# PSUM bank assignment and start-up ordering around the first projection pair, and residual and merge adds moved to accumulating DMAs

A Trainium2 kernel in Tile, reviewed for correctness before it was run.

## The reference

~~~python
import jax, jax.numpy as jnp
from jax import lax
import numpy as np
D_MODEL = 1024
BATCH = 1
SEQ = 1024
DEPTH = 1
CHUNK = 64
CONV_WIDTH = D_MODEL
CONV_GROUPS = 16
CONV_K = 3
LRU_WIDTH = D_MODEL
LRU_HEADS = 16
LRU_HEAD_DIM = LRU_WIDTH // LRU_HEADS
LRU_CONV_K = 4
LRU_C = 8.0
D_FF = ((-(-8 * D_MODEL // 3)) + 255) // 256 * 256
RMS_EPS = 1e-6
IN_WIDTHS = (CONV_WIDTH, CONV_WIDTH, CONV_WIDTH, LRU_WIDTH, LRU_WIDTH, D_MODEL, D_MODEL)
IN_TOTAL = sum(IN_WIDTHS)
SPLIT_POINTS = tuple(int(v) for v in np.cumsum(IN_WIDTHS)[:-1])
kernel_name = "hybrid_shortconv_rglru_gated_merge"
def rmsnorm(x, g):
    xf = x.astype(jnp.float32)
    var = jnp.mean(xf * xf, axis=-1, keepdims=True)
    return (xf * lax.rsqrt(var + RMS_EPS) * g.astype(jnp.float32)).astype(x.dtype)
def causal_depthwise_conv(x, w, b=None):
    K = w.shape[0]
    S = x.shape[1]
    xp = jnp.pad(x, ((0, 0), (K - 1, 0), (0, 0)))
    y = xp[:, 0:S] * w[0]
    for k in range(1, K):
        y = y + xp[:, k:k + S] * w[k]
    if b is not None:
        y = y + b
    return y
def rg_lru(x, w_a, b_a, w_x, b_x, lam):
    Bsz, S, W = x.shape
    f32 = jnp.float32
    xf = x.astype(f32)
    xh = xf.reshape(Bsz, S, LRU_HEADS, LRU_HEAD_DIM)
    r = jax.nn.sigmoid(jnp.einsum('bshd,hde->bshe', xh, w_a.astype(f32)).reshape(Bsz, S, W) + b_a.astype(f32))
    i = jax.nn.sigmoid(jnp.einsum('bshd,hde->bshe', xh, w_x.astype(f32)).reshape(Bsz, S, W) + b_x.astype(f32))
    log_a = -LRU_C * r * jax.nn.softplus(-lam.astype(f32))
    a = jnp.exp(log_a)
    b = jnp.sqrt(-jnp.expm1(2.0 * log_a)) * (i * xf)
    n_chunks = S // CHUNK
    a_c = a.reshape(Bsz, n_chunks, CHUNK, W)
    b_c = b.reshape(Bsz, n_chunks, CHUNK, W)
    def combine(left, right):
        a_l, b_l = left
        a_r, b_r = right
        return a_l * a_r, a_r * b_l + b_r
    a_cum, h_loc = lax.associative_scan(combine, (a_c, b_c), axis=2)
    def step(h_prev, inp):
        a_cum_k, h_loc_k = inp
        h = h_loc_k + a_cum_k * h_prev[:, None, :]
        return h[:, -1], h
    h0 = jnp.zeros((Bsz, W), f32)
    _, hs = lax.scan(step, h0, (jnp.moveaxis(a_cum, 1, 0), jnp.moveaxis(h_loc, 1, 0)))
    return jnp.moveaxis(hs, 0, 1).reshape(Bsz, S, W).astype(x.dtype)
def setup_inputs(seed: int = 0) -> dict:
    key = jax.random.key(seed)
    ks = jax.random.split(key, 24)
    f32 = jnp.float32
    nrm = lambda k, shape, fan_in: jax.random.normal(k, shape, f32) * (fan_in ** -0.5)
    x = jax.random.normal(ks[0], (BATCH, SEQ, D_MODEL), f32)
    ln1_g = 1.0 + 0.02 * jax.random.normal(ks[1], (DEPTH, D_MODEL), f32)
    w_in = nrm(ks[2], (DEPTH, D_MODEL, IN_TOTAL), D_MODEL)
    conv_a_w = nrm(ks[3], (DEPTH, CONV_K, CONV_WIDTH), CONV_K)
    conv_b_w = nrm(ks[4], (DEPTH, LRU_CONV_K, LRU_WIDTH), LRU_CONV_K)
    conv_b_b = 0.02 * jax.random.normal(ks[5], (DEPTH, LRU_WIDTH), f32)
    lru_wa = nrm(ks[6], (DEPTH, LRU_HEADS, LRU_HEAD_DIM, LRU_HEAD_DIM), LRU_HEAD_DIM)
    lru_ba = 0.02 * jax.random.normal(ks[7], (DEPTH, LRU_WIDTH), f32)
    lru_wx = nrm(ks[8], (DEPTH, LRU_HEADS, LRU_HEAD_DIM, LRU_HEAD_DIM), LRU_HEAD_DIM)
    lru_bx = 0.02 * jax.random.normal(ks[9], (DEPTH, LRU_WIDTH), f32)
    u = jax.random.uniform(ks[10], (DEPTH, LRU_WIDTH), f32, 0.9, 0.999)
    s = u ** (1.0 / LRU_C)
    lru_lambda = jnp.log(s) - jnp.log1p(-s)
    w_out_a = nrm(ks[11], (DEPTH, CONV_WIDTH, D_MODEL), CONV_WIDTH)
    w_out_b = nrm(ks[12], (DEPTH, LRU_WIDTH, D_MODEL), LRU_WIDTH)
    gate_bias = 0.02 * jax.random.normal(ks[13], (DEPTH, 2, D_MODEL), f32)
    w_o = nrm(ks[14], (DEPTH, D_MODEL, D_MODEL), D_MODEL)
    ln2_g = 1.0 + 0.02 * jax.random.normal(ks[15], (DEPTH, D_MODEL), f32)
    w_ffn_gate = nrm(ks[16], (DEPTH, D_MODEL, D_FF), D_MODEL)
    w_ffn_up = nrm(ks[17], (DEPTH, D_MODEL, D_FF), D_MODEL)
    w_ffn_down = nrm(ks[18], (DEPTH, D_FF, D_MODEL), D_FF)
    final_g = 1.0 + 0.02 * jax.random.normal(ks[19], (D_MODEL,), f32)
    return {"x": x, "ln1_g": ln1_g, "w_in": w_in, "conv_a_w": conv_a_w,
            "conv_b_w": conv_b_w, "conv_b_b": conv_b_b, "lru_wa": lru_wa,
            "lru_ba": lru_ba, "lru_wx": lru_wx, "lru_bx": lru_bx,
            "lru_lambda": lru_lambda, "w_out_a": w_out_a, "w_out_b": w_out_b,
            "gate_bias": gate_bias, "w_o": w_o, "ln2_g": ln2_g,
            "w_ffn_gate": w_ffn_gate, "w_ffn_up": w_ffn_up,
            "w_ffn_down": w_ffn_down, "final_g": final_g}
def reference(x, ln1_g, w_in, conv_a_w, conv_b_w, conv_b_b, lru_wa, lru_ba,
              lru_wx, lru_bx, lru_lambda, w_out_a, w_out_b, gate_bias, w_o,
              ln2_g, w_ffn_gate, w_ffn_up, w_ffn_down, final_g):
    for l in range(DEPTH):
        h = rmsnorm(x, ln1_g[l])
        proj = h @ w_in[l]
        b_a, c_a, x_a, x_b, g_b, gate_a_logit, gate_b_logit = jnp.split(proj, SPLIT_POINTS, axis=-1)
        y_a = b_a * causal_depthwise_conv(c_a * x_a, conv_a_w[l])
        u_b = causal_depthwise_conv(x_b, conv_b_w[l], conv_b_b[l])
        y_b = rg_lru(u_b, lru_wa[l], lru_ba[l], lru_wx[l], lru_bx[l], lru_lambda[l])
        y_b = y_b * jax.nn.gelu(g_b)
        merged = (jax.nn.sigmoid(gate_a_logit + gate_bias[l, 0]) * (y_a @ w_out_a[l])
                  + jax.nn.sigmoid(gate_b_logit + gate_bias[l, 1]) * (y_b @ w_out_b[l]))
        x = x + merged @ w_o[l]
        h = rmsnorm(x, ln2_g[l])
        x = x + (jax.nn.silu(h @ w_ffn_gate[l]) * (h @ w_ffn_up[l])) @ w_ffn_down[l]
    return rmsnorm(x, final_g)
_drawn_inputs = setup_inputs
def setup_inputs(seed=0):
    import zlib
    import numpy as np
    out = dict(_drawn_inputs(seed))
    spreads = {}
    factors = {'ln1_g': 2.743,
     'lru_ba': 59.662,
     'lru_bx': 54.703,
     'gate_bias': 8.0,
     'ln2_g': 12.072,
     'final_g': 8.047,
     'conv_b_b': 4.791}
    for name, (base, spread) in spreads.items():
        noise = np.random.default_rng([zlib.crc32(name.encode()), seed]).standard_normal(out[name].shape)
        drawn = base * np.exp(spread * noise) if base else spread * noise
        out[name] = __import__('jax').numpy.asarray(drawn.astype(out[name].dtype))
    for name, factor in factors.items():
        out[name] = (out[name] * factor).astype(out[name].dtype)
    return out
~~~

## The kernel before

This version passed the check below.

~~~python
from collections import deque
from contextlib import ExitStack
import concourse.bass as bass
import concourse.tile as tile
from concourse import mybir
from concourse._compat import with_exitstack
F32 = mybir.dt.float32
F32R = mybir.dt.float32r
AF = mybir.ActivationFunctionType
ALU = mybir.AluOpType
P = 128
T = 1024
D = 1024
KT = D // P
HN = 512
H0, H1 = slice(0, HN), slice(HN, T)
NFF = 22
EPS = 1e-6
NF, NW, NRAW, NSUM, NS, NT = 28, 6, 6, 3, 5, 10
LEAD = 5
GROUPS = ((0, 3), (3, 3), (6, 3))
LAST = 18
PIECES = ((0, 512), (512, 256), (768, 256))
V_CA, V_CB, V_CBB, V_BA, V_BX, V_LAM = 0, 24, 56, 64, 72, 80
V_GA, V_GB, V_G1, V_G2, V_GF = 88, 96, 104, 112, 120
NV = 128
PRODS = {
    "P1": ("A11", "B11", "a", True),
    "P5": ("S1", "T1", "c", True),
    "P6": ("S2", "T2", "b", False),
    "P2": ("A12", "B21", "a", False),
    "P7": ("S3", "T3", "b", False),
    "P4": ("A22", "T4", "b", False),
    "P3": ("S4", "B22", "c", False),
}
FORMS = ("B11", "T1", "T2", "B21", "T3", "T4", "B22")
@with_exitstack
def trunk(ctx: ExitStack, tc: tile.TileContext, xT, w_first, w_std, w_more, w_in, w_ob, w_oa, w_o, w_gu, wd0, wd1, wd2, w_dl,
          lru, vec, out):
    nc = tc.nc
    cp = ctx.enter_context(tc.tile_pool(name="cp", bufs=1))
    sb = ctx.enter_context(tc.tile_pool(name="sb", bufs=1))
    dr = ctx.enter_context(tc.tile_pool(name="dr", bufs=1, space=bass.MemoryType.DRAM))
    pp = ctx.enter_context(tc.tile_pool(name="pp", bufs=2, space=bass.MemoryType.PSUM))
    cnt = [0]
    def nm(s):
        cnt[0] += 1
        return f"{s}{cnt[0]}"
    def form(s):
        return sb.tile([P, 2, HN], F32R, tag="f", name=nm(s), bufs=NF)
    def wide(s, dt=F32):
        return sb.tile([P, T], dt, tag="f", name=nm(s), bufs=NF)
    def wtile(s):
        return sb.tile([P, 2, HN], F32R, tag="w", name=nm(s), bufs=NW)
    def raw_t(s):
        return sb.tile([P, HN], F32, tag="raw", name=nm(s), bufs=NRAW)
    def sum_t(s, dt=F32):
        return sb.tile([P, HN], dt, tag="sum", name=nm(s), bufs=NSUM)
    pool = {"s": tc.tile_pool(name="lp", bufs=1)}
    pool["now"] = pool["s"].__enter__()
    def second_pool():
        tick(1000)
        pool["s"].__exit__(None, None, None)
        pool["now"] = ctx.enter_context(tc.tile_pool(name="vp", bufs=1))
        pool["late"] = True
    def half(s, dt=F32):
        if "late" in pool:
            return sum_t(s, dt)
        return pool["now"].tile([P, HN], dt, tag="s", name=nm(s), bufs=NS)
    def late_t(s):
        return pool["now"].tile([P, T], F32, tag="v", name=nm(s), bufs=2)
    def tt(s):
        return sb.tile([P, T], F32, tag="t", name=nm(s), bufs=NT)
    def bank(tag):
        return pp.tile([P, HN], F32, tag=tag, name=nm("ps" + tag), bufs=2)
    sc = cp.tile([P, NV], F32, name="sc")
    nc.gpsimd.dma_start(sc, vec)
    ones_r = cp.tile([P, P], F32R, name="ones_r")
    nc.vector.memset(ones_r.bitcast(F32), 1.0)
    epst = cp.tile([P, 1], F32, name="epst")
    nc.vector.memset(epst, EPS)
    def col(base, c):
        return sc[:, base + c : base + c + 1]
    def split(src, hi, lo):
        nc.scalar.activation(hi, src, AF.Copy)
        nc.vector.tensor_sub(lo, src, hi.bitcast(F32))
    def split_w(src, s, n=HN):
        w = wtile(s)
        split(src, w[:, 0, :n], w[:, 1, :n])
        return w
    def mm(o, l, r, start, stop):
        nc.tensor.matmul(o, lhsT=l, rhs=r, start=start, stop=stop, skip_group_check=True)
    def sum_split(S, banks, tile_of):
        for h, b in zip((H0, H1), banks):
            hi, lo = tile_of("shi"), tile_of("slo")
            split(S[:, h], hi, lo)
            for i, s in enumerate((lo, hi)):
                mm(b, ones_r, s, i == 0, i == 1)
    def rstd(pst, R, v, y):
        n = pst.shape[-1]
        if n > 256:
            nc.scalar.activation(y, pst, AF.Ln, scale=1.0 / D, bias=epst[:, 0:1])
            nc.scalar.activation(y, y, AF.Exp, scale=-0.5)
        else:
            nc.scalar.activation(y, pst, AF.Sqrt, scale=1.0 / D, bias=epst[:, 0:1])
        nc.vector.tensor_scalar(v, pst, 1.0 / D, EPS, op0=ALU.mult, op1=ALU.add)
        if n <= 256:
            nc.vector.reciprocal(y, y)
        nc.vector.tensor_mul(v, v, y)
        nc.vector.scalar_tensor_tensor(v, v, -0.5, y, op0=ALU.mult, op1=ALU.mult)
        nc.vector.scalar_tensor_tensor(R, v, 1.5, y, op0=ALU.add, op1=ALU.mult)
    def form_steps(y, F, qs):
        def keep(n, q, src):
            f = form(n.lower())
            split(src, f[:, 0, :], f[:, 1, :])
            F[n][q] = f
        def b11(q):
            a, b = y[2 * q], y[2 * q + 1]
            keep("B11", q, a[:, H0])
            nc.vector.tensor_sub(a[:, H0], a[:, H0], a[:, H1])
        def b21(q):
            a, b = y[2 * q], y[2 * q + 1]
            keep("B21", q, b[:, H0])
            nc.vector.tensor_sub(b[:, H0], b[:, H0], a[:, H0])
        def t2(q):
            a, b = y[2 * q], y[2 * q + 1]
            nc.vector.tensor_add(a[:, H0], b[:, H1], a[:, H0])
            keep("T2", q, a[:, H0])
        def t1(q):
            keep("T1", q, y[2 * q][:, H0])
        def t3(q):
            a, b = y[2 * q], y[2 * q + 1]
            nc.vector.tensor_sub(a[:, H1], a[:, H1], b[:, H1])
            keep("T3", q, a[:, H1])
        def t4(q):
            keep("T4", q, y[2 * q + 1][:, H0])
        def b22(q):
            keep("B22", q, y[2 * q + 1][:, H1])
        return [[lambda q=q, f=f: f(q) for q in qs] for f in (b11, t1, t2, b21, t3, t4, b22)]
    seq = []
    class Pair:
        def __init__(self, w, F, nk, ev, c11=None):
            self.w, self.F, self.nk, self.ev, self.c11 = w, F, nk, ev, c11
            self.wf = {}
            self.raw = None
            self.classic = self.lone = False
            self.banks = {}
            self.before, self.after = {}, {}
    def add_stage(pairs, late=False):
        for i, p in enumerate(pairs):
            plist.append(p)
            full = [(p, x, 0, p.nk) for x in ("P1", "P5", "P6", "P2", "P7")]
            prev = add_stage.prev
            end = [] if prev is None else [(prev, x, 0, prev.nk) for x in ("P4", "P3")]
            if late and i < 2:
                p.classic, p.lone = True, i == 0
                part = [(p, x, 0, p.nk - 1) for x in ("P1", "P5", "P6")]
                if i == 0:
                    seq.extend(part[:2] + end[:1] + part[2:] + end[1:])
                else:
                    seq.extend(part)
                    for o in pairs[:2]:
                        seq.extend((o, x, o.nk - 1, o.nk) for x in ("P1", "P5", "P6"))
                    a, b = ([(o, x, 0, o.nk) for x in ("P2", "P7")] for o in pairs[:2])
                    seq.extend(a + b[:1] + end + b[1:])
            elif end:
                seq.extend(full[:2] + end[:1] + full[2:3] + end[1:] + full[3:])
            else:
                seq.extend(full)
            add_stage.prev = p
    add_stage.prev = None
    plist = []
    def end_stages():
        seq.extend((add_stage.prev, x, 0, add_stage.prev.nk) for x in ("P4", "P3"))
    def load_w(p):
        if p.raw is not None:
            return
        p.raw, p.sums = {}, {}
        order = ("A11", "A21", "A22", "A12") if p.lone else ("A11", "A22", "A21", "A12")
        for n in order:
            i = ("A11", "A12", "A21", "A22").index(n)
            p.raw[n] = raw_t("raw")
            nc.sync.dma_start(p.raw[n][:, : p.nk * P], p.w[:, i].rearrange("p k m -> p (k m)"))
    def left_form(p, x):
        n = PRODS[x][0]
        if n in p.wf:
            return
        c = p.nk * P
        load_w(p)
        if n == "A11" and p is not plist[-1]:
            load_w(plist[plist.index(p) + 1])
        r, s = p.raw, p.sums
        def add(t, a, b, n=n):
            nc.vector.tensor_add(t[:, :c], a[:, :c], b[:, :c])
            s[n] = t
        if n == "S1":
            add(sum_t("s"), r["A21"], r["A22"])
        if n == "S2":
            add(s["S1"], s["S1"], r["A11"])
        if n == "S4":
            add(s["S2"], s["S2"], r["A12"])
        if n == ("S2" if p.lone else "S3"):
            add(sum_t("s"), r["A11"], r["A21"], "S3")
        p.wf[n] = split_w((s[n] if n in s else r[n])[:, :c], "w" + n.lower(), c)
    bg = deque()
    def tick(n=1):
        for _ in range(n):
            if bg:
                bg.popleft()()
    def product(p, x, k0, k1):
        wn, bn, tag, opens = PRODS[x]
        if tag not in p.banks:
            p.banks[tag] = bank(tag)
        b, w = p.banks[tag], p.wf[wn]
        for k in range(k0, k1):
            f = p.F[bn][k]
            for n, (i, j) in enumerate(((1, 0), (0, 1), (0, 0))):
                mm(b, w[:, i, k * P : (k + 1) * P], f[:, j, :],
                   (opens or p.classic and x == "P6") and k == 0 and n == 0, k == p.nk - 1 and n == 2)
    def evacuate(p, x):
        b = p.banks
        if x == "P1":
            p.t = tt("ca"), tt("cb")
            if p.classic:
                nc.scalar.activation(p.t[1][:, H0], b["a"], AF.Copy)
            else:
                b["b"] = bank("b")
                nc.scalar.activation(b["b"], b["a"], AF.Copy, scale=-1.0)
        t0, t1 = p.t
        if x == "P5" and not p.classic:
            nc.scalar.activation(t1[:, H1], b["c"], AF.Copy)
        if x == "P6":
            if p.classic:
                nc.vector.tensor_sub(t0[:, H1], b["b"], t1[:, H0])
            else:
                nc.scalar.activation(t0[:, H1], b["b"], AF.Copy)
        if x == "P2":
            if p.c11:
                p.c11(0, t0[:, H0], b["a"])
            else:
                nc.scalar.activation(t0[:, H0], b["a"], AF.Copy)
        if x == "P7":
            if p.classic:
                nc.vector.tensor_sub(t1[:, H1], b["b"], t1[:, H0])
                nc.vector.tensor_sub(t1[:, H1], t1[:, H1], b["c"])
            else:
                nc.vector.tensor_sub(t1[:, H1], b["b"], t1[:, H1])
        if x == "P4":
            if p.classic:
                nc.vector.tensor_sub(t1[:, H0], b["b"], t1[:, H0])
            elif p.c11:
                p.c11(1, t1[:, H0], b["b"])
            else:
                nc.scalar.activation(t1[:, H0], b["b"], AF.Copy)
        if x == "P3":
            nc.vector.tensor_sub(t0[:, H1], b["c"], t0[:, H1])
            p.ev(t0, t1)
    def new_forms(nk=4):
        return {n: [None] * nk for n in FORMS}
    def at_last(pair, y, F, qs):
        early = 2 if len(qs) < len(F["B11"]) else 4
        for i, group in enumerate(form_steps(y, F, qs)):
            x = ("P5", "P5", "P2" if early == 2 else "P6", "P2", "P7", "P4", "P3")[i]
            if i < 2:
                group, rest = group[:early], group[early:]
                pair.after.setdefault("P2", []).extend(rest)
            pair.after.setdefault(x, []).extend(group)
    dsa = [dr.tile([P, T], F32, name=f"dsa{c}") for c in range(KT)]
    dsb = [dr.tile([P, T], F32, name=f"dsb{c}") for c in range(KT)]
    dya = [dr.tile([P, T], F32, name=f"dya{c}") for c in range(KT)]
    dyb = [dr.tile([P, T], F32, name=f"dyb{c}") for c in range(KT)]
    dmb = [dr.tile([P, T], F32, name=f"dmb{c}") for c in range(KT)]
    dx2 = [dr.tile([P, T], F32, name=f"dx2{c}") for c in range(KT)]
    dmi = [dr.tile([P, T], F32, name=f"dmi{c}") for c in range(NFF)]
    lam = sc[:, V_LAM : V_LAM + 8]
    sp = cp.tile([P, 8], F32, name="sp")
    e1 = cp.tile([P, 8], F32, name="e1")
    e2 = cp.tile([P, 8], F32, name="e2")
    e3 = cp.tile([P, 8], F32, name="e3")
    cpos = cp.tile([P, 8], F32, name="cpos")
    cneg = cp.tile([P, 8], F32, name="cneg")
    def softplus():
        nc.scalar.activation(e1, lam, AF.Abs)
        nc.scalar.activation(e1, e1, AF.Exp, scale=-1.0)
        nc.gpsimd.tensor_scalar(e2, e1, 2.0, None, op0=ALU.add)
        nc.vector.reciprocal(e2, e2)
        nc.gpsimd.tensor_mul(e1, e1, e2)
        nc.gpsimd.tensor_mul(e2, e1, e1)
        nc.gpsimd.tensor_scalar(e3, e2, 2.0 / 17, 2.0 / 15, op0=ALU.mult, op1=ALU.add)
        for d in (13, 11, 9, 7, 5, 3, 1):
            nc.gpsimd.tensor_mul(e3, e3, e2)
            nc.gpsimd.tensor_scalar(e3, e3, 2.0 / d, None, op0=ALU.add)
        nc.gpsimd.tensor_mul(e3, e3, e1)
        nc.gpsimd.tensor_scalar(sp, lam, -1.0, 0.0, op0=ALU.mult, op1=ALU.max)
        nc.gpsimd.tensor_add(sp, sp, e3)
        nc.gpsimd.tensor_scalar(cpos, sp, 8.0, None, op0=ALU.mult)
        nc.gpsimd.tensor_scalar(cneg, sp, -8.0, None, op0=ALU.mult)
    def conv_taps(u, src, base, nk, which=None):
        for k in which or range(nk - 1):
            sh = nk - 1 - k
            nc.vector.scalar_tensor_tensor(
                u[:, sh:], src[:, : T - sh], base(k), u[:, sh:], op0=ALU.mult, op1=ALU.add
            )
    hs = [None] * KT
    def lru_steps(c, xb):
        st = {}
        def conv():
            u = tt("u")
            st["u"] = u
            nc.scalar.activation(u, xb, AF.Identity, scale=col(V_CB + 24, c), bias=col(V_CBB, c))
            conv_taps(u, xb, lambda k: col(V_CB + 8 * k, c), 4, (0,))
        def conv2():
            conv_taps(st["u"], xb, lambda k: col(V_CB + 8 * k, c), 4, (1, 2))
        def weights():
            r = raw_t("lraw")
            nc.sync.dma_start(r[:, : 2 * P], lru[c].rearrange("p g m -> p (g m)"))
            w = pool["now"].tile([P, 2, 2 * P], F32R, tag="lw", name=nm("lw"), bufs=1)
            split(r[:, : 2 * P], w[:, 0], w[:, 1])
            st["w"] = w[:, 0], w[:, 1]
        def gates(h):
            u = st["u"]
            if h is H0:
                weights()
            hi, lo = half("uh", F32R), half("ul", F32R)
            split(u[:, h], hi, lo)
            whi, wlo = st["w"]
            bs = bank("x"), bank("x")
            for g, b in enumerate(bs):
                gs = slice(g * P, (g + 1) * P)
                for n, (l, r) in enumerate(((wlo, hi), (whi, lo), (whi, hi))):
                    mm(b, l[:, gs], r, n == 0, n == 2)
            r, i = half("r"), half("i")
            nc.scalar.activation(r, bs[0], AF.Sigmoid, bias=col(V_BA, c))
            nc.scalar.activation(i, bs[1], AF.Sigmoid, bias=col(V_BX, c))
            st["r"], st["i"] = r, i
        def decay(h):
            r = st["r"]
            a, w = half("aa"), half("w")
            nc.scalar.activation(a, r, AF.Exp, scale=cneg[:, c : c + 1])
            nc.scalar.activation(r, r, AF.Tanh, scale=cpos[:, c : c + 1])
            nc.scalar.activation(w, a, AF.Square)
            nc.gpsimd.tensor_mul(st["i"], st["i"], st["u"][:, h])
            nc.vector.scalar_tensor_tensor(w, w, 1.0, r, op0=ALU.add, op1=ALU.mult)
            nc.scalar.activation(w, w, AF.Sqrt)
            st["a"], st["b"] = a, w
        def scan(h):
            u, a, w = st["u"], st["a"], st["b"]
            nc.vector.tensor_mul(w, w, st["i"])
            init = 0.0 if h is H0 else u[:, HN - 1 : HN]
            nc.vector.tensor_tensor_scan(u[:, h], a, w, init, op0=ALU.mult, op1=ALU.add)
            if h is H1:
                hs[c] = u
        return [conv, conv2, lambda: gates(H0), lambda: decay(H0), lambda: scan(H0),
                lambda: gates(H1), lambda: decay(H1), lambda: scan(H1)]
    def ev_xb(q):
        def f(t0, t1):
            for c, t in ((2 * q, t0), (2 * q + 1, t1)):
                bg.extend(lru_steps(c, t))
        return f
    def ev_g(q):
        def f(t0, t1):
            for t in (t0, t1):
                nc.scalar.activation(t[:, H1], t[:, H1], AF.Gelu_apprx_tanh)
            def step(c, t):
                nc.vector.tensor_mul(t, t, hs[c])
                nc.gpsimd.dma_start(dyb[c], t)
            bg.extend(lambda c=c, t=t: step(c, t) for c, t in ((2 * q, t0), (2 * q + 1, t1)))
        return f
    def gate_done(c, t, base, dst):
        nc.scalar.activation(t, t, AF.Sigmoid, bias=col(base, c))
        nc.gpsimd.dma_start(dst[c], t)
    def ev_gate(q, base, dst):
        def f(t0, t1):
            for i, t in enumerate((t0, t1)):
                nc.scalar.activation(t[:, H1], t[:, H1], AF.Sigmoid, bias=col(base, 2 * q + i))
                nc.gpsimd.dma_start(dst[2 * q + i], t)
        return f
    def c11_act(func, base=None, q=0):
        def f(i, dst, src):
            if base is None:
                nc.scalar.activation(dst, src, func)
            else:
                nc.scalar.activation(dst, src, func, bias=col(base, 2 * q + i))
        return f
    cx = {}
    def ev_c(q):
        def f(t0, t1):
            cx[q] = t0, t1
        return f
    def ev_x(q):
        def f(t0, t1):
            def step(i, t):
                c, s = 2 * q + i, cx[q][i]
                nc.vector.tensor_mul(s, s, t)
                nc.scalar.activation(t, s, AF.Copy, scale=col(V_CA + 16, c))
            def step2(i, t):
                conv_taps(t, cx[q][i], lambda k: col(V_CA + 8 * k, 2 * q + i), 3)
                if i == 1:
                    cx[q] = t0, t1
            for i, t in enumerate((t0, t1)):
                bg.append(lambda i=i, t=t: step(i, t))
                bg.append(lambda i=i, t=t: step2(i, t))
        return f
    def ev_b(q):
        def f(t0, t1):
            def step(i, t):
                nc.vector.tensor_mul(t, t, cx[q][i])
                nc.gpsimd.dma_start(dya[2 * q + i], t)
            bg.extend(lambda i=i, t=t: step(i, t) for i, t in enumerate((t0, t1)))
        return f
    xs, wfs, h1 = [], [], []
    std = [[bank(t), bank(t)] for t in "abc"]
    sums = [bank("x"), bank("x")]
    for _ in range(10):
        nc.tensor.matmul(sums[0][:, :P], lhsT=ones_r, rhs=ones_r, start=True, stop=True)
    raws = []
    def load_first(k):
        x = tt("x")
        src = xT[k * P : (k + 1) * P, :]
        r = raw_t("raw")
        if k == 0:
            nc.sync.dma_start(x[:, H0], src[:, H0])
            nc.scalar.dma_start(r[:, : 3 * P], w_first[k])
            nc.sync.dma_start(x[:, H1], src[:, H1])
        else:
            nc.sync.dma_start(r[:, : 3 * P], w_first[k])
            nc.sync.dma_start(x, src)
        xs.append(x)
        raws.append(r)
    def std_mm(k, w, cols, banks):
        hi, lo = h1[k]
        for h, b in zip((H0, H1), banks):
            for n, (l, r) in enumerate(((1, hi), (0, lo), (0, hi))):
                r2 = r if n != 1 else lo
                mm(b, w[:, l, cols], (hi, lo, hi)[n][:, h], k == 0 and n == 0, k == KT - 1 and n == 2)
    LAG = 2
    S = wide("S")
    def small(s, dt=F32):
        return pool["now"].tile([P, HN], dt, tag="s", name=nm(s), bufs=NS)
    def first_mm(k):
        for n in range(3):
            std_mm(k, wfs[k], slice(n * P, (n + 1) * P), std[n])
    load_first(0)
    load_first(1)
    for k in range(KT):
        if k + 2 < KT:
            load_first(k + 2)
        x = xs[k]
        wfs.append(split_w(raws[k][:, : 3 * P], "wf", 3 * P))
        hi, lo = wide("h", F32R), wide("h", F32R)
        for hh in ((H0, H1) if k == 0 else (slice(0, T),)):
            nc.scalar.activation(hi[:, hh], x[:, hh], AF.Copy, scale=col(V_G1, k))
            nc.vector.scalar_tensor_tensor(
                lo[:, hh], x[:, hh], col(V_G1, k), hi[:, hh].bitcast(F32), op0=ALU.mult, op1=ALU.subtract
            )
        h1.append((hi, lo))
        if k == 0:
            nc.scalar.activation(S, x, AF.Square)
        else:
            for hh in (H0, H1):
                sq = small("sq")
                nc.scalar.activation(sq, x[:, hh], AF.Square)
                nc.vector.tensor_add(S[:, hh], S[:, hh], sq)
        if k == KT - 1:
            R = tt("R")
            sum_split(S, sums, lambda s: small(s, F32R))
            for h, b in zip((H0, H1), sums):
                rstd(b, R[:, h], small("v"), small("y"))
        if k >= LAG:
            first_mm(k - LAG)
    for k in range(KT - LAG, KT):
        first_mm(k)
    def std_out(c, banks):
        for h, b in zip((H0, H1), banks):
            g = small("sg")
            nc.vector.tensor_mul(g, b, R[:, h])
            nc.scalar.activation(g, g, AF.Sigmoid, bias=col(V_GA, c))
            nc.gpsimd.dma_start(dsa[c][:, h], g)
    def std_w(src, n=HN):
        r = raw_t("raw")
        nc.sync.dma_start(r[:, :n], src)
        return split_w(r[:, :n], "ws", n)
    last = [bank("x"), bank("x")]
    w4 = [std_w(w_std[:, 4 * i : 4 * i + 4].rearrange("p k m -> p (k m)")) for i in range(2)]
    for c in (1, 2):
        std_out(c, std[c])
    for k in range(KT):
        std_mm(k, w4[k // 4], slice((k % 4) * P, (k % 4 + 1) * P), last)
    more = [[bank(t), bank(t)] for t in "cb"]
    w5 = [std_w(w_more[i]) for i in range(4)]
    for k in range(KT):
        for n in range(2):
            std_mm(k, w5[k // 2], slice((2 * (k % 2) + n) * P, (2 * (k % 2) + n + 1) * P), more[n])
    F1 = new_forms()
    for k in range(KT):
        nc.vector.scalar_tensor_tensor(xs[k], xs[k], col(V_G1, k), R, op0=ALU.mult, op1=ALU.mult)
    std_out(0, std[0])
    steps = form_steps(xs, F1, range(4))
    softplus()
    pairs = []
    n_in = [0]
    def proj(ev, c11=None):
        pairs.append(Pair(w_in[n_in[0]], F1, 4, ev, c11))
        n_in[0] += 1
    for q in range(4):
        proj(ev_xb(q))
        proj(ev_c(q))
        proj(ev_x(q))
        proj(ev_b(q))
        proj(ev_g(q), c11_act(AF.Gelu_apprx_tanh))
    for q in range(3, 4):
        proj(ev_gate(q, V_GA, dsa), c11_act(AF.Sigmoid, V_GA, q))
    for q in range(4):
        proj(ev_gate(q, V_GB, dsb), c11_act(AF.Sigmoid, V_GB, q))
    add_stage(pairs)
    first_pair = pairs[0]
    def loads_before(pair, x, src, n0, n1, into):
        def f():
            for c in range(n0, n1):
                t = tt("y")
                nc.gpsimd.dma_start(t, src[c])
                into[c - n0] = t
        pair.before.setdefault(x, []).append(f)
    F2, y2 = new_forms(), [None] * KT
    pairs[-3].before.setdefault("P1", []).append(second_pool)
    loads_before(pairs[-2], "P7", dyb, 0, KT, y2)
    pairs[-1].before.setdefault("P1", []).append(lambda: at_last(pairs[-1], y2, F2, range(4)))
    def loaded(src, c0):
        ts = late_t("ld"), late_t("ld")
        for i, t in enumerate(ts):
            nc.gpsimd.dma_start(t, src[c0 + i])
        return ts
    def ev_ob(q):
        def f(t0, t1):
            for i, (t, s) in enumerate(zip((t0, t1), loaded(dsb, 2 * q))):
                nc.vector.tensor_mul(t, t, s)
                nc.gpsimd.dma_start(dmb[2 * q + i], t)
        return f
    pb = [Pair(w_ob[q], F2, 4, ev_ob(q)) for q in range(4)]
    add_stage(pb)
    F3, y3 = new_forms(), [None] * KT
    loads_before(pb[-2], "P7", dya, 0, KT, y3)
    pb[-1].before.setdefault("P1", []).append(lambda: at_last(pb[-1], y3, F3, range(4)))
    mg = [None] * KT
    F4 = new_forms()
    def ev_oa(q):
        def f(t0, t1):
            s = loaded(dsa, 2 * q)
            for i, t in enumerate((t0, t1)):
                nc.vector.tensor_mul(t, t, s[i])
            s = loaded(dmb, 2 * q)
            for i, t in enumerate((t0, t1)):
                nc.vector.tensor_add(t, t, s[i])
                mg[2 * q + i] = t
            if q == 3:
                for group in form_steps(mg, F4, (3,)):
                    for g in group:
                        g()
        return f
    pa_ = [Pair(w_oa[q], F3, 4, ev_oa(q)) for q in range(4)]
    add_stage(pa_)
    pa_[-1].before.setdefault("P1", []).append(lambda: at_last(pa_[-1], mg, F4, range(3)))
    F5, h2, S2 = new_forms(), [None] * KT, {}
    def ev_o(q):
        def f(t0, t1):
            xs_ = loaded([xT[m * P : (m + 1) * P, :] for m in range(KT)], 2 * q)
            for i, (t, x) in enumerate(zip((t0, t1), xs_)):
                m = 2 * q + i
                nc.vector.tensor_add(x, x, t)
                nc.scalar.activation(t, x, AF.Copy, scale=col(V_G2, m))
                h2[m] = t
                nc.gpsimd.dma_start(dx2[m], x)
                if m == 0:
                    S2[0] = pool["now"].tile([P, T], F32, name="S2")
                for h in (H0, H1):
                    if m == 0:
                        nc.scalar.activation(S2[0][:, h], x[:, h], AF.Square)
                    else:
                        sq = sum_t("sq")
                        nc.scalar.activation(sq, x[:, h], AF.Square)
                        nc.vector.tensor_add(S2[0][:, h], S2[0][:, h], sq)
            if q == 3:
                for group in form_steps(h2, F5, (3,)):
                    for g in group:
                        g()
        return f
    po = [Pair(w_o[q], F4, 4, ev_o(q)) for q in range(4)]
    add_stage(po, late=True)
    po[-1].before.setdefault("P1", []).append(lambda: at_last(po[-1], h2, F5, range(3)))
    gs = {}
    def norm2():
        S, st = S2[0], {}
        def parts():
            st["hi"], st["lo"] = (pool["now"].tile([P, T], F32R, tag="v", name=nm(s), bufs=2) for s in ("nh", "nl"))
            split(S, st["hi"], st["lo"])
        def sums():
            st["b"] = bank("x"), bank("x")
            for h, b in zip((H0, H1), st["b"]):
                for i, s in enumerate((st["lo"], st["hi"])):
                    mm(b, ones_r, s[:, h], i == 0, i == 1)
        def root():
            st["y"] = y = late_t("ny")
            for h, b in zip((H0, H1), st["b"]):
                nc.scalar.activation(y[:, h], b, AF.Ln, scale=1.0 / D, bias=epst[:, 0:1])
        def root2():
            st["v"] = v = late_t("nv")
            nc.scalar.activation(st["y"], st["y"], AF.Exp, scale=-0.5)
            for h, b in zip((H0, H1), st["b"]):
                nc.vector.tensor_scalar(v[:, h], b, 1.0 / D, EPS, op0=ALU.mult, op1=ALU.add)
        def newton():
            v, y = st["v"], st["y"]
            nc.vector.tensor_mul(v, v, y)
            nc.vector.scalar_tensor_tensor(v, v, -0.5, y, op0=ALU.mult, op1=ALU.mult)
        def newton2():
            nc.vector.scalar_tensor_tensor(S, st["v"], 1.5, st["y"], op0=ALU.add, op1=ALU.mult)
        bg.extend((parts, sums, root, root2, newton, newton2))
    def ev_fg(i):
        def f(t0, t1):
            gs[i] = t0, t1
            def silu(t):
                for h in (H0, H1):
                    nc.vector.tensor_mul(t[:, h], t[:, h], S2[0][:, h])
                nc.scalar.activation(t, t, AF.Silu)
            def scale(t):
                nc.vector.tensor_mul(t, t, S2[0])
            bg.extend(lambda g=g, t=t: g(t) for g in (silu, scale) for t in (t0, t1))
        return f
    def ev_fu(i):
        def f(t0, t1):
            def step(n, t):
                nc.vector.tensor_mul(t, t, gs[i][n])
                nc.gpsimd.dma_start(dmi[2 * i + n], t)
            bg.extend(lambda n=n, t=t: step(n, t) for n, t in enumerate((t0, t1)))
        return f
    pf = []
    for i in range(NFF // 2):
        pf.append(Pair(w_gu[2 * i], F5, 4, ev_fg(i)))
        pf.append(Pair(w_gu[2 * i + 1], F5, 4, ev_fu(i)))
    add_stage(pf, late=True)
    pf[1].after.setdefault("P6", []).append(norm2)
    x2 = [None] * KT
    NL = NFF - LAST
    ml, mids, wl = [None] * NL, [None] * NL, [None] * KT
    prev = pf
    pds = []
    for gi, ((q0, n), w) in enumerate(zip(GROUPS, (wd0, wd1, wd2))):
        F, y = new_forms(n), [None] * (2 * n)
        def ev_d(q, gi=gi):
            def f(t0, t1):
                for i, (t, s) in enumerate(zip((t0, t1), loaded(dx2, 2 * q))):
                    m = 2 * q + i
                    nc.vector.tensor_add(t, t, s)
                    if gi < len(GROUPS) - 1:
                        nc.gpsimd.dma_start(dx2[m], t)
                    else:
                        x2[m] = t
            return f
        loads_before(prev[-2], "P7", dmi, 2 * q0, 2 * (q0 + n), y)
        if gi == len(GROUPS) - 1:
            loads_before(prev[-1], "P6", dmi, LAST, NFF, ml)
        prev[-1].before.setdefault("P1", []).append(
            lambda p=prev[-1], y=y, F=F, n=n: at_last(p, y, F, range(n)))
        pds.append([Pair(w[q], F, n, ev_d(q)) for q in range(4)])
        add_stage(pds[-1])
        prev = pds[-1]
    end_stages()
    def mid_split(j):
        hi, lo = wide("mh", F32R), wide("ml", F32R)
        split(ml[j], hi, lo)
        mids[j] = hi, lo
    def wl_split(m):
        r = raw_t("raw")
        nc.sync.dma_start(r, w_dl[m])
        wl[m] = form("wl")
        split(r, wl[m][:, 0], wl[m][:, 1])
    for j in range(NL):
        pds[-1][0].after.setdefault(("P7", "P4", "P3", "P3")[j], []).append(lambda j=j: mid_split(j))
    for m in range(KT):
        x = ("P1", "P5", "P5", "P6", "P6", "P2", "P2", "P7")[m]
        pds[-1][-1].after.setdefault(x, []).append(lambda m=m: wl_split(m))
    ones_f = ones_r.bitcast(F32)
    parts = {}
    class Piece:
        def __init__(self, o, n):
            self.o, self.n = o, n
            self.xs, self.sq, self.steps = [], [], []
        def product(self, m, tag):
            o, n = self.o, self.n
            p = bank(tag)[:, :n]
            for i in range(NL):
                hi, lo = mids[i]
                for z, (l, r) in enumerate(((1, hi), (0, lo), (0, hi))):
                    mm(p, wl[m][:, l, i * P : (i + 1) * P], r[:, o : o + n], i == 0 and z == 0, i == NL - 1 and z == 2)
            x = x2[m][:, o : o + n]
            nc.vector.tensor_add(x, x, p)
            self.xs.append(x)
            q = wide("sq")[:, :n]
            nc.scalar.activation(q, x, AF.Square)
            self.sq.append(q)
            if 2 < m < 6 if o + n == T else m > 1:
                nc.vector.tensor_add(self.sq[0], self.sq[0], self.sq.pop(1))
        def norm(self):
            n = self.n
            q = bank("x")[:, :n]
            for i, s in enumerate(self.sq):
                mm(q, ones_f, s, i == 0, i == len(self.sq) - 1)
            y, v, t = (wide("r")[:, :n] for _ in range(3))
            rstd(q, y, v, t)
            self.steps = [lambda m=m: self.step(m, y) for m in range(KT)]
        def step(self, m, R):
            o, n = self.o, self.n
            if m % 2 == 0:
                self.tile = wide("o")
            i = m % 2
            dst = self.tile[:, i * n : (i + 1) * n]
            nc.vector.scalar_tensor_tensor(dst, self.xs[m], col(V_GF, m), R, op0=ALU.mult, op1=ALU.mult)
            if i:
                dma = nc.sync if m % 4 == 1 else nc.scalar
                dma.dma_start(
                    out[(m - 1) * P : (m + 1) * P, o : o + n].rearrange("(i p) t -> p i t", p=P),
                    self.tile[:, : 2 * n].rearrange("p (i t) -> p i t", i=2),
                )
    parts = [Piece(*a) for a in PIECES]
    def ahead(ms):
        def f():
            for m in ms:
                parts[0].product(m, "ax"[m % 2])
        return f
    pds[-1][-1].after.setdefault("P7", []).append(ahead((0, 1)))
    pds[-1][-1].after.setdefault("P4", []).append(ahead((2, 3)))
    for group in steps[:2]:
        for g in group:
            g()
    order = [(p, x) for p, x, k0, k1 in seq]
    wi = [0]
    def feed(upto):
        while wi[0] < min(upto, len(order)):
            left_form(*order[wi[0]])
            wi[0] += 1
    feed(2)
    for n, group in enumerate(steps[2:]):
        for g in group:
            g()
        if n < 3:
            std_out(3 + n, (last, *more)[n])
        feed(3 + n)
    feed(LEAD + 1)
    for i, (p, x, k0, k1) in enumerate(seq):
        if k0 == 0:
            for f in p.before.pop(x, ()):
                f()
        product(p, x, k0, k1)
        if k1 == p.nk:
            evacuate(p, x)
        feed(i + 2 + LEAD)
        if k1 == p.nk:
            for f in p.after.pop(x, ()):
                f()
        tick(1)
    for i, p in enumerate(parts):
        for m in range(len(p.xs), KT):
            p.product(m, "bca"[m % 3])
            if i and m == 2:
                parts[i - 1].norm()
            for d in parts[:i]:
                if d.steps:
                    d.steps.pop(0)()
    for p in parts:
        if p is parts[-1]:
            p.norm()
        for f in p.steps:
            f()
def kernel(x, ln1_g, w_in, conv_a_w, conv_b_w, conv_b_b, lru_wa, lru_ba, lru_wx, lru_bx, lru_lambda,
           w_out_a, w_out_b, gate_bias, w_o, ln2_g, w_ffn_gate, w_ffn_up, w_ffn_down, final_g):
    import numpy as np
    import concourse.bacc as bacc
    from concourse.bass_utils import run_bass_kernel_spmd
    def cols(a):
        a = np.asarray(a)
        return a.reshape(-1, KT, P).transpose(2, 0, 1).reshape(P, -1)
    def chunks(w):
        w = np.asarray(w)
        k, n = w.shape
        return w.reshape(k // P, P, n // P, P).transpose(2, 1, 0, 3)
    def paired(w, tiles, k0=0, nk=None):
        w = w[np.asarray(tiles)]
        nk = w.shape[2] // 2 if nk is None else nk
        w = w[:, :, 2 * k0 : 2 * (k0 + nk)]
        w = w.reshape(-1, 2, P, nk, 2, P).transpose(0, 2, 1, 4, 3, 5)
        return np.ascontiguousarray(w).reshape(-1, P, 4, nk, P)
    vec = np.concatenate(
        [cols(a) for a in (conv_a_w[0], conv_b_w[0], conv_b_b[0], lru_ba[0], lru_bx[0], lru_lambda[0],
                           gate_bias[0], ln1_g[0], ln2_g[0], final_g)], axis=1)
    wi = chunks(w_in[0])
    C_B, C_C, C_X, C_XB, C_G, C_GA, C_GB = range(0, 56, 8)
    first = np.ascontiguousarray(wi[C_GA : C_GA + 3].transpose(2, 1, 0, 3)).reshape(KT, P, 3 * P)
    tiles = []
    for q in range(4):
        for c in (C_XB, C_C, C_X, C_B, C_G):
            tiles += [c + 2 * q, c + 2 * q + 1]
    tiles += list(range(C_GA + 6, C_GA + 8)) + list(range(C_GB, C_GB + 8))
    wg, wu, wd = chunks(w_ffn_gate[0]), chunks(w_ffn_up[0]), chunks(w_ffn_down[0])
    pg, pu = paired(wg, range(NFF)), paired(wu, range(NFF))
    wdl = wd[:, :, LAST:]
    wa, wx = np.asarray(lru_wa)[0], np.asarray(lru_wx)[0]
    lru = np.zeros((KT, P, 2, P), wa.dtype)
    for c in range(KT):
        for g, w in enumerate((wa, wx)):
            lru[c, :64, g, :64] = w[2 * c]
            lru[c, 64:, g, 64:] = w[2 * c + 1]
    arrays = {
        "xT": np.ascontiguousarray(np.asarray(x)[0].T),
        "w_first": first,
        "w_std": np.ascontiguousarray(wi[C_GA + 3]),
        "w_more": np.ascontiguousarray(wi[C_GA + 4 : C_GA + 6].reshape(2, P, 4, 2, P).transpose(2, 1, 3, 0, 4)).reshape(4, P, 4 * P),
        "w_in": paired(wi, tiles),
        "w_ob": paired(chunks(w_out_b[0]), range(KT)),
        "w_oa": paired(chunks(w_out_a[0]), range(KT)),
        "w_o": paired(chunks(w_o[0]), range(KT)),
        "w_gu": np.ascontiguousarray(np.stack([pg, pu], axis=1)).reshape(NFF, P, 4, 4, P),
        "wd0": paired(wd, range(KT), *GROUPS[0]),
        "wd1": paired(wd, range(KT), *GROUPS[1]),
        "wd2": paired(wd, range(KT), *GROUPS[2]),
        "w_dl": np.ascontiguousarray(wdl).reshape(KT, P, -1),
        "lru": lru,
        "vec": np.ascontiguousarray(vec),
    }
    nc = bacc.Bacc("TRN2", target_bir_lowering=False, num_devices=1)
    args = [nc.dram_tensor(f"in_{n}", a.shape, mybir.dt.from_np(a.dtype), kind="ExternalInput").ap()
            for n, a in arrays.items()]
    o = nc.dram_tensor("out_0", (D, T), F32, kind="ExternalOutput").ap()
    with tile.TileContext(nc) as tc:
        trunk(tc, *args, o)
    r = run_bass_kernel_spmd(nc, [{f"in_{n}": a for n, a in arrays.items()}], core_ids=[0])
    return np.ascontiguousarray(r.results[0]["out_0"].T)[None]
~~~

## The change

The change starts the first Strassen pair earlier. Two standard-product columns move to other PSUM tags, and the later operand forms and two gate evacuations are queued behind the first pair's products instead of before them. It also takes most merge and residual additions off VectorE: GpSimd-issued DMAs with `accum_op=ALU.add` add into SBUF or DRAM. The last pair of a chain keeps the VectorE add where latency matters.

~~~diff
--- before.py
+++ after.py
@@ -479,22 +479,23 @@
     def std_w(src, n=HN):
         r = raw_t("raw")
         nc.sync.dma_start(r[:, :n], src)
         return split_w(r[:, :n], "ws", n)
-    last = [bank("x"), bank("x")]
     w4 = [std_w(w_std[:, 4 * i : 4 * i + 4].rearrange("p k m -> p (k m)")) for i in range(2)]
     for c in (1, 2):
         std_out(c, std[c])
+    last = [bank("b"), bank("b")]
     for k in range(KT):
         std_mm(k, w4[k // 4], slice((k % 4) * P, (k % 4 + 1) * P), last)
-    more = [[bank(t), bank(t)] for t in "cb"]
+    more = [[bank(t), bank(t)] for t in "cx"]
     w5 = [std_w(w_more[i]) for i in range(4)]
     for k in range(KT):
         for n in range(2):
             std_mm(k, w5[k // 2], slice((2 * (k % 2) + n) * P, (2 * (k % 2) + n + 1) * P), more[n])
     F1 = new_forms()
     for k in range(KT):
         nc.vector.scalar_tensor_tensor(xs[k], xs[k], col(V_G1, k), R, op0=ALU.mult, op1=ALU.mult)
+    std_out(3, last)
     std_out(0, std[0])
     steps = form_steps(xs, F1, range(4))
     softplus()
     pairs = []
@@ -547,11 +548,14 @@
         def f(t0, t1):
             s = loaded(dsa, 2 * q)
             for i, t in enumerate((t0, t1)):
                 nc.vector.tensor_mul(t, t, s[i])
-            s = loaded(dmb, 2 * q)
+            s = loaded(dmb, 2 * q) if q == 3 else None
             for i, t in enumerate((t0, t1)):
-                nc.vector.tensor_add(t, t, s[i])
+                if s:
+                    nc.vector.tensor_add(t, t, s[i])
+                else:
+                    nc.gpsimd.dma_start(t, dmb[2 * q + i], accum_op=ALU.add)
                 mg[2 * q + i] = t
             if q == 3:
                 for group in form_steps(mg, F4, (3,)):
                     for g in group:
@@ -565,9 +569,12 @@
         def f(t0, t1):
             xs_ = loaded([xT[m * P : (m + 1) * P, :] for m in range(KT)], 2 * q)
             for i, (t, x) in enumerate(zip((t0, t1), xs_)):
                 m = 2 * q + i
-                nc.vector.tensor_add(x, x, t)
+                if q == 3:
+                    nc.vector.tensor_add(x, x, t)
+                else:
+                    nc.gpsimd.dma_start(x, t, accum_op=ALU.add)
                 nc.scalar.activation(t, x, AF.Copy, scale=col(V_G2, m))
                 h2[m] = t
                 nc.gpsimd.dma_start(dx2[m], x)
                 if m == 0:
@@ -646,15 +653,19 @@
     for gi, ((q0, n), w) in enumerate(zip(GROUPS, (wd0, wd1, wd2))):
         F, y = new_forms(n), [None] * (2 * n)
         def ev_d(q, gi=gi):
             def f(t0, t1):
-                for i, (t, s) in enumerate(zip((t0, t1), loaded(dx2, 2 * q))):
+                final = gi == len(GROUPS) - 1
+                s = loaded(dx2, 2 * q) if final and q == 3 else None
+                for i, t in enumerate((t0, t1)):
                     m = 2 * q + i
-                    nc.vector.tensor_add(t, t, s)
-                    if gi < len(GROUPS) - 1:
-                        nc.gpsimd.dma_start(dx2[m], t)
+                    if s:
+                        nc.vector.tensor_add(t, t, s[i])
+                    elif final:
+                        nc.gpsimd.dma_start(t, dx2[m], accum_op=ALU.add)
                     else:
-                        x2[m] = t
+                        nc.gpsimd.dma_start(dx2[m], t, accum_op=ALU.add)
+                    x2[m] = t
             return f
         loads_before(prev[-2], "P7", dmi, 2 * q0, 2 * (q0 + n), y)
         if gi == len(GROUPS) - 1:
             loads_before(prev[-1], "P6", dmi, LAST, NFF, ml)
@@ -730,21 +741,18 @@
     pds[-1][-1].after.setdefault("P4", []).append(ahead((2, 3)))
     for group in steps[:2]:
         for g in group:
             g()
+    for x, group in zip(("P1", "P5", "P6", "P2", "P7"), steps[2:]):
+        first_pair.after.setdefault(x, []).extend(group)
+    first_pair.after["P1"].insert(0, lambda: std_out(4, more[0]))
+    first_pair.after["P1"].insert(1, lambda: std_out(5, more[1]))
     order = [(p, x) for p, x, k0, k1 in seq]
     wi = [0]
     def feed(upto):
         while wi[0] < min(upto, len(order)):
             left_form(*order[wi[0]])
             wi[0] += 1
-    feed(2)
-    for n, group in enumerate(steps[2:]):
-        for g in group:
-            g()
-        if n < 3:
-            std_out(3 + n, (last, *more)[n])
-        feed(3 + n)
     feed(LEAD + 1)
     for i, (p, x, k0, k1) in enumerate(seq):
         if k0 == 0:
             for f in p.before.pop(x, ()):
~~~

## The check

The check is the build for the chip, then a run in the instruction-level simulator with its race detector on. The run must end, and the outputs must be finite and agree with the reference within bounds. The ways it can end:

A. it passes
B. a data race: two accesses to the same memory (SBUF, PSUM or DRAM) that nothing orders, a PSUM bank conflict among them
C. a semaphore race: a wait that different increments can meet, or an increment or clear that is not ordered with a wait and can change what the wait sees
D. deadlock or hang: instructions wait on each other for ever, whether the build finds the cycle, the simulator stops, or the run times out
E. NaN or inf turns up in an output or on the way
F. wrong values: finite, but they differ from the reference by more than the check allows
G. a read of memory that was never written or still holds another tile's data, or an access out of bounds
H. the build refuses the kernel: no space, an operand or instruction that the hardware rules do not allow, or a check of the builder such as low-precision accumulation
I. the chip stops the program with an error

## The review, before the run

**PSUM banks.** There are four tags of two banks each, eight in all, as before.
- `last` now takes tag "b". Its previous owner `std[1]` is read by `std_out(1, …)` just above the new `last = [bank("b"), bank("b")]`.
- `more` takes "c", freed by `std_out(2)`, and "x", freed when `rstd` has read `sums`.
- The first pair needs "a" for P1, freed by `std_out(0, std[0])`. It needs "b" in `evacuate(P1)`, freed by `std_out(3, last)`. Both are emitted before the loop.
- It needs "c" in P5. `std_out(4, more[0])` is inserted at the head of `after["P1"]`, and that list runs before the P5 product allocates its bank.
- "x" is next wanted by the LRU gates, which are queued only after the first pair's P3. `std_out(5, more[1])` comes well before that.

**Written bits in "b".** P6 does not open a group. It accumulates onto the ACT seed `nc.scalar.activation(b["b"], b["a"], AF.Copy, scale=-1.0)`. The Trainium skill's PSUM page says ACT writes leave the bits alone, so the last matmul in that bank must have set all of them. That matmul is now `last`, which covers 128 partitions by 512 columns in both banks. The bits are set and P6 adds.

**Forms before use.** The first pair runs as P1, P5, P6, P2, P7, then P4 at position 7 and P3 at position 9.
- B11 and T1 are made before the loop.
- T2 follows P1 and is used by P6. B21 follows P5 and is used by P2. T3 follows P6 and is used by P7.
- T4 follows P2 and is used by P4. B22 follows P7 and is used by P3.
- The second pair starts at position 5. Its P6 and later products find every form made.
- The in-place updates of `xs` keep their order b11, t2, b21, t3.

**Slots.**
- Tag "t" has 10. `xs` and `R` hold 9. The first pair's `cb` is first written at P5 and is the tenth. Its `ca` is written at P6 and needs `R`, whose last reader is `std_out(5)` after P1. The second pair's tiles come at positions 6 and 8, after t3 has freed the even `xs` tiles.
- Tag "f" has 28. The forms are 28, and `S` and the 16 `h` tiles are dead once the `more` matmuls end, which precede P1 on TensorE.
- Tag "w" has 6. `feed(LEAD + 1)` makes six forms before P1, where the old loop made seven, so pressure falls.
- Raw and sum tiles are first written in the same order as before.
- Tag "v" has 2. `ev_oa` and `ev_d` now take fewer of them, so no new wait appears.
- The tight spot with `ml` and `y` before the last down group keeps its allocation order. The accumulate into `dx2` replaces a load, an add and a store.

**Accumulating DMAs.** All are issued from GpSimd, fp32 to fp32, which the Trainium skill's DMA page requires for accumulation. Each names every destination element once. The same page warns that another access to those bytes must wait, so each chain needs a tracked dependency.
- `dma_start(t, dmb[…], accum_op=ALU.add)`: `t` was written whole by `tensor_mul`, and `dmb` by an earlier DMA. The forms read `t` afterwards.
- `dma_start(x, t, accum_op=ALU.add)`: `x` was written by its load. The ACT write of `t` comes after the DMA's read of `t`, and ACT's read of `x` comes after the DMA's write.
- `dma_start(dx2[m], t, accum_op=ALU.add)`: `dx2` is written in `ev_o`, added to by groups 0 and 1, and read by group 2, all on one tracked DRAM tile.

Even if the destination counts only as a write, write-after-write and read-after-write edges order every step on it. Both halves of `t0` and `t1` are written by P3, so no accumulate reads unwritten bytes.

**Values.** Each sum has the same two fp32 addends. `x2[m] = t` in groups 0 and 1 only sets a Python reference, which group 2 overwrites before `ahead` reads it. In `ev_oa`, `ev_o` and the last down group, the pairs with `q == 3` keep the VectorE add with tiles from `loaded`.

The least trusted place is the SBUF-to-SBUF accumulate in `ev_o`. Its destination was just filled by another GpSimd DMA, so it rests on a wait between two DMAs from one issuer. Tile tracks DMA completion by semaphore, so that wait should be there.

Chances: A 0.85, B 0.04, C 0.01, D 0.03, E 0.01, F 0.02, G 0.01, H 0.03, I 0.00.

Forecast: A.

## The result

The version passed the check. It also gave the right result on a Trainium2 chip.

## Which parts matter

Each of these was run through the same check:

- the change without its part at lines 497 to 553 (from `std_out(0, std[0])`) of the kernel before: produced NaN or inf ("NonfiniteError: dsa3_78 has 131072 nan elements, 100%")
- the change without its part at lines 569 to 569 (from `nc.vector.tensor_add(x, x, t)`) of the kernel before: passed the check
- the change without its part at lines 650 to 656 (from `for i, (t, s) in enumerate(zip((t0, t1), loaded(dx2, 2 * q))):`) of the kernel before: passed the check

## Why

The pass rests, among other things, on these: every gate tile is still written, every bank is read before its next owner, and every accumulating DMA is ordered like an ordinary write.

**The moved gate evacuations.** The old start-up loop called `std_out(3 + n, (last, *more)[n])` for columns 3, 4 and 5, and the change removes it. The calls come back as `std_out(3, last)` before `std_out(0, std[0])`, and as two entries at the head of `first_pair.after["P1"]`. Columns 1, 2 and 0 keep their calls, and `ev_gate(q, V_GA, dsa)` with q = 3 writes 6 and 7, so all eight `dsa` tiles are written.

The first left-out run shows what one missing call does. It took away the new `std_out(3, last)`, while the old loop stayed deleted. It ended with `dsa3_78 has 131072 nan elements, 100%`. That count is 128 × 1024, one whole DRAM tile never written, and `ev_oa` loads it for q = 1. The part also covers the `ev_oa` edit, but the named tile points to the missing call.

**PSUM banks.** Each tag has two banks.
- `last` takes "b" after `std_out(1, std[1])` in code, and `std_out(3, last)` reads it before `evacuate` of P1 takes its own "b".
- `more[0]` holds both "c" banks. `std_out(4, more[0])` sits in `after["P1"]`, ahead of P5's `bank("c")`.
- `more[1]` holds both "x" banks. `std_out(5, more[1])` precedes the LRU gates, which are queued only after the first pair's P3.

Queuing `std_out(4, more[0])` after P5 would put a "c" reader behind P5's request for that bank in code order. The outcome is not run.

**The seeded accumulation.** P6 does not open a group; it adds onto the ACT copy in `b["b"]`. Each `last` bank was written by matmuls over 128 partitions and 512 columns, so its written bits are set and P6 adds. The earlier kernel left "b" in the same state through `more[1]`. A "b" owner covering fewer columns could have left some bits clear there; not run.

**The deferred forms.** T2 is made after P1 and first used by P6; B21, T3, T4 and B22 likewise precede P2, P7, P4 and P3. The in-place edits of `xs` keep their order. Each group has at least one product to spare; attaching it to the product that first uses it would place that matmul before its operand was made; not run.

**Tag "t".** `xs` and `R` fill nine of ten slots. The first pair's `cb` takes the tenth at P5. Its `ca` is first written at P6, after `std_out(5, more[1])` has made the last read of `R`.

**The accumulating DMAs.** In `ev_o`, `x` is filled by a load, added to by `nc.gpsimd.dma_start(x, t, accum_op=ALU.add)`, and then read by ACT. ACT's rewrite of `t` follows the DMA's read of it. In `ev_d`, `dx2[m]` is written in `ev_o`, added to in groups 0 and 1 and read in group 2. Tile tracks these as dependencies on named tiles, and the race detector reported nothing. The addends are the same two fp32 values as before.

With the `ev_o` accumulate or the `ev_d` edits left out, the check still passed. Neither edit is needed for the rest to be right.

**Not settled.** No run removed the wait in front of an accumulate. The `ev_oa` accumulate was left out only together with `std_out(3, last)`. The tag changes and the deferred form lists were never left out singly.

## On a chip

A simulator pass does not by itself show that silicon keeps each accumulate's read and later write clear of another access to the same bytes; the Trainium skill's page "DMA: Bandwidth & Descriptors" says a write landing in between is lost, and that the completion wait is the remedy. The result reports the right output on a Trainium2 chip, which supports the ordering here but cannot exclude an interleaving that depends on timing.

## The review in hindsight

The forecast was right. The deciding steps were pairing each bank's last reader with its next owner, and noticing that P6 depends on the bits left by `last`.

There is one real gap. The review treats `std_out(3, …)`, `std_out(4, …)` and `std_out(5, …)` as bank releases, as in "freed by `std_out(3, last)`", and `std_out(5)` also as the last reader of `R`. It never counts that all eight `dsa` tiles are still written after the old loop is deleted. The left-out run shows that this coverage is what the check catches first when one call is lost. Listing the `std_out` calls together with `ev_gate` for q = 3 would have closed the point.

The sentence "that wait should be there" about the `ev_o` accumulate was an expectation drawn from how Tile works, not a line of code. The pass agrees with it. The wording on "fp32 to fp32" also leans too far: the page ties accumulation to GpSimd issue and does not ask for that dtype.

## What to carry to other kernels

When a loop of evacuations is broken up and its calls are moved, list every destination tile and find the writes that still cover all of it; in the first left-out run a single lost call left a whole DRAM tile unwritten and the run ended in NaN. When an add becomes an accumulating DMA, treat the destination as both read and written, and find the wait before it and the wait after it. When a PSUM tag gets a new owner, check what that owner leaves in the written bits if a later group starts without clearing them.
